# A change to a kernel

A Trainium2 kernel in Tile for eight cores. Each change is traced through the code before it is run; then its result is given, and at the end why.

## The inputs

From the reference program:

~~~python
D_MODEL = 1024
BATCH = 1
SEQ = 512
DEPTH = 1
D_MIX = D_MODEL
D_RNN = D_MIX // 2
RNN_BLOCKS = 8
RNN_BW = D_RNN // RNN_BLOCKS
CONV_W = 4
RG_C = 8.0
D_ATT = D_MIX - D_RNN
HEAD_DIM = 64
N_HEADS = D_ATT // HEAD_DIM
Q_BLOCK = 128
D_FF = 2816
N_IN = 2 * D_RNN + 3 * D_ATT
EPS = 1e-6
kernel_name = "hybrid_rglru_stickbreaking_macaron"
_drawn_inputs = setup_float32
def setup_float32(seed: int = 0) -> dict:
    key = jax.random.key(0)
    ks = jax.random.split(key, 24)
    f32 = jnp.float32
    def nrm(k, shape, scale):
        return jax.random.normal(k, shape, f32) * scale
    def gain(k, n):
        return 1.0 + 0.02 * jax.random.normal(k, (DEPTH, n), f32)
    a_base = jax.random.uniform(ks[13], (DEPTH, D_RNN), f32, 0.9, 0.999)
    s = a_base ** (1.0 / RG_C)
    rg_lambda = jnp.log(s) - jnp.log1p(-s)
    return {
        "x": nrm(ks[0], (BATCH, SEQ, D_MODEL), 1.0),
        "ffn1_norm": gain(ks[1], D_MODEL),
        "ffn1_w_gate": nrm(ks[2], (DEPTH, D_MODEL, D_FF), D_MODEL ** -0.5),
        "ffn1_w_up": nrm(ks[3], (DEPTH, D_MODEL, D_FF), D_MODEL ** -0.5),
        "ffn1_w_down": nrm(ks[4], (DEPTH, D_FF, D_MODEL), D_FF ** -0.5),
        "mix_norm": gain(ks[5], D_MODEL),
        "w_in": nrm(ks[6], (DEPTH, D_MODEL, N_IN), D_MODEL ** -0.5),
        "conv_w": nrm(ks[7], (DEPTH, CONV_W, D_RNN), CONV_W ** -0.5),
        "conv_b": nrm(ks[8], (DEPTH, D_RNN), 0.01),
        "rg_w_a": nrm(ks[9], (DEPTH, RNN_BLOCKS, RNN_BW, RNN_BW), RNN_BW ** -0.5),
        "rg_b_a": nrm(ks[10], (DEPTH, D_RNN), 0.01),
        "rg_w_x": nrm(ks[11], (DEPTH, RNN_BLOCKS, RNN_BW, RNN_BW), RNN_BW ** -0.5),
        "rg_b_x": nrm(ks[12], (DEPTH, D_RNN), 0.01),
        "rg_lambda": rg_lambda,
        "q_norm": gain(ks[14], HEAD_DIM),
        "k_norm": gain(ks[15], HEAD_DIM),
        "rnn_out_norm": gain(ks[16], D_RNN),
        "attn_out_norm": gain(ks[17], D_ATT),
        "w_out": nrm(ks[18], (DEPTH, D_MIX, D_MODEL), D_MIX ** -0.5),
        "ffn2_norm": gain(ks[19], D_MODEL),
        "ffn2_w_gate": nrm(ks[20], (DEPTH, D_MODEL, D_FF), D_MODEL ** -0.5),
        "ffn2_w_up": nrm(ks[21], (DEPTH, D_MODEL, D_FF), D_MODEL ** -0.5),
        "ffn2_w_down": nrm(ks[22], (DEPTH, D_FF, D_MODEL), D_FF ** -0.5),
    }
def setup_float32(seed=0):
    import zlib
    import numpy as np
    out = dict(_drawn_inputs(seed))
    spreads = {}
    factors = {'ffn1_norm': 5.355,
     'mix_norm': 2.892,
     'rg_b_a': 64.0,
     'rg_b_x': 64.0,
     'q_norm': 8.0,
     'k_norm': 8.0,
     'rnn_out_norm': 133.124,
     'attn_out_norm': 137.052,
     'ffn2_norm': 30.559,
     'conv_b': 6.765}
    for name, (base, spread) in spreads.items():
        noise = np.random.default_rng([zlib.crc32(name.encode()), seed]).standard_normal(out[name].shape)
        drawn = base * np.exp(spread * noise) if base else spread * noise
        out[name] = __import__('jax').numpy.asarray(drawn.astype(out[name].dtype))
    for name, factor in factors.items():
        out[name] = (out[name] * factor).astype(out[name].dtype)
    return out
def setup_inputs():
    return {k: jnp.asarray(v).astype(jnp.bfloat16) for k, v in setup_float32(0).items()}
~~~

## The kernel

This version passes the check below.

~~~python
import concourse.bass as bass
import concourse.tile as tile
from concourse import mybir
AF = mybir.ActivationFunctionType
ALU = mybir.AluOpType
BF = mybir.dt.bfloat16
F32 = mybir.dt.float32
HF = mybir.dt.float16
I32 = mybir.dt.int32
G8 = [list(range(8))]
EPS = 1e-6
NEG = -1e30
FCH = ((0, 128), (128, 128), (256, 96))
def input_shard_spec():
    s = ("core_a", "core_b", "hbm")
    col = (None, None, s)
    return {
        "ffn1_w_gate": col,
        "ffn1_w_up": col,
        "ffn1_w_down": (None, s, None),
        "ffn2_w_gate": col,
        "ffn2_w_up": col,
        "ffn2_w_down": (None, s, None),
        "conv_w": col,
        "conv_b": (None, s),
        "rg_w_a": (None, s, None, None),
        "rg_b_a": (None, s),
        "rg_w_x": (None, s, None, None),
        "rg_b_x": (None, s),
        "rg_lambda": (None, s),
    }
def kernel(tc, ins, outs):
    nc = tc.nc
    pid = nc.partition_id()
    out = outs[0][0]
    x = ins["x"][0]
    with tc.sbuf_pool(name="sb", bufs=1) as sb, tc.sbuf_pool(name="wk", bufs=2) as wk, tc.psum_pool(
        name="ps", bufs=8
    ) as pp:
        def S(shape, dt, name, tag=None):
            return sb.tile(shape, dt, name=name, tag=tag or name)
        def W(shape, dt, name, bufs=None):
            return wk.tile(shape, dt, name=name, bufs=bufs) if bufs else wk.tile(shape, dt, name=name)
        def PS(shape, dt=F32):
            return pp.tile(shape, dt, name="ps", tag="ps")
        xt = [S([128, 1024], BF, f"xt{t}") for t in range(4)]
        for t in range(2):
            nc.sync.dma_start(out=xt[t][:], in_=x[128 * t : 128 * t + 128, :])
        vec = S([41, 128], BF, "vec")
        nc.vector.memset(vec[:], 0.0)
        dq = nc.scalar
        dq.dma_start(out=vec[0:8, :], in_=ins["ffn1_norm"].rearrange("o (c p) -> (o c) p", p=128))
        dq.dma_start(out=vec[8:16, :], in_=ins["mix_norm"].rearrange("o (c p) -> (o c) p", p=128))
        dq.dma_start(out=vec[16:24, :], in_=ins["ffn2_norm"].rearrange("o (c p) -> (o c) p", p=128))
        dq.dma_start(out=vec[24:32, 0:64], in_=ins["rnn_out_norm"].rearrange("o (c p) -> (o c) p", p=64))
        dq.dma_start(out=vec[24:32, 64:128], in_=ins["attn_out_norm"].rearrange("o (c p) -> (o c) p", p=64))
        dq.dma_start(out=vec[32:33, 0:64], in_=ins["q_norm"][:, :])
        dq.dma_start(out=vec[32:33, 64:128], in_=ins["k_norm"][:, :])
        dq.dma_start(out=vec[33:37, 0:64], in_=ins["conv_w"][0])
        dq.dma_start(out=vec[37:38, 0:64], in_=ins["conv_b"][:, :])
        dq.dma_start(out=vec[38:39, 0:64], in_=ins["rg_b_a"][:, :])
        dq.dma_start(out=vec[39:40, 0:64], in_=ins["rg_b_x"][:, :])
        dq.dma_start(out=vec[40:41, 0:64], in_=ins["rg_lambda"][:, :])
        def load_ffn(pref):
            wg = S([128, 3, 8, 128], BF, pref + "g")
            wu = S([128, 3, 8, 128], BF, pref + "u")
            wd = S([128, 3, 1024], BF, pref + "d")
            return wg, wu, wd
        def dma_gu(pref, wg, wu, f):
            f0, fn = FCH[f]
            vg = ins[pref + "_w_gate"][0].rearrange("(c p) f -> p c f", p=128)
            vu = ins[pref + "_w_up"][0].rearrange("(c p) f -> p c f", p=128)
            nc.sync.dma_start(out=wg[:, f, :, 0:fn], in_=vg[:, :, f0 : f0 + fn])
            nc.sync.dma_start(out=wu[:, f, :, 0:fn], in_=vu[:, :, f0 : f0 + fn])
        def dma_d(pref, wd):
            v = ins[pref + "_w_down"][0]
            nc.sync.dma_start(out=wd[:, 0:2, :], in_=v[0:256, :].rearrange("(c p) d -> p c d", p=128))
            nc.sync.dma_start(out=wd[0:96, 2, :], in_=v[256:352, :])
        w1 = load_ffn("f1")
        w2 = load_ffn("f2")
        for f in range(3):
            dma_gu("ffn1", w1[0], w1[1], f)
        for t in range(2, 4):
            nc.sync.dma_start(out=xt[t][:], in_=x[128 * t : 128 * t + 128, :])
        dma_d("ffn1", w1[2])
        xo = S([64, 1024], BF, "xo")
        xh = x.rearrange("(h r s) d -> h r s d", h=2, r=8)
        for h in range(2):
            nc.sync.dma_start(
                out=xo[32 * h : 32 * h + 32, :],
                in_=xh[h, bass.ds(pid, 1), :, :].rearrange("o s d -> (o s) d"),
            )
        wi = S([128, 8, 5, 64], BF, "wi")
        w5 = ins["w_in"][0].rearrange("(c p) (g n) -> p c g n", p=128, g=5)
        for g in range(5):
            nc.sync.dma_start(out=wi[:, :, g, :], in_=w5[:, :, g, bass.ds(pid * 64, 64)])
        wax = S([64, 2, 64], BF, "wax")
        nc.sync.dma_start(out=wax[:, 0, :], in_=ins["rg_w_a"][0, 0])
        nc.sync.dma_start(out=wax[:, 1, :], in_=ins["rg_w_x"][0, 0])
        wo = S([128, 8, 1024], BF, "wo")
        nc.sync.dma_start(out=wo[0:64, :, :], in_=ins["w_out"][0, 0:512, :].rearrange("(c p) d -> p c d", p=64))
        nc.sync.dma_start(out=wo[64:128, :, :], in_=ins["w_out"][0, 512:1024, :].rearrange("(c p) d -> p c d", p=64))
        for f in range(3):
            dma_gu("ffn2", w2[0], w2[1], f)
        dma_d("ffn2", w2[2])
        gp = nc.gpsimd
        ident = S([128, 128], BF, "ident")
        identh = S([128, 128], HF, "identh")
        negm = S([128, 128], BF, "negm")
        bones512 = S([128, 2], BF, "bones512")
        ind64 = S([128, 2], BF, "ind64")
        onec = S([128, 1], BF, "onec")
        mhalf = S([128, 4], F32, "mhalf")
        ones32 = S([32, 128], F32, "ones32")
        zer = S([128, 512], F32, "zer")
        gp.memset(ident[:], 0.0)
        gp.affine_select(
            out=ident[:], in_=ident[:], compare_op=ALU.not_equal, fill=1.0, base=0, pattern=[[-1, 128]], channel_multiplier=1
        )
        gp.tensor_copy(identh[:], ident[:])
        gp.memset(mhalf[:], -0.5)
        gp.memset(negm[:], 0.0)
        gp.affine_select(
            out=negm[:], in_=negm[:], compare_op=ALU.is_gt, fill=NEG, base=0, pattern=[[-1, 128]], channel_multiplier=1
        )
        for t_, v_ in ((bones512, 1.0 / 512), (ind64, 1.0 / 64)):
            gp.memset(t_[:], 0.0)
            gp.memset(t_[0:64, 0:1], v_)
            gp.memset(t_[64:128, 1:2], v_)
        gp.memset(onec[:], 1.0 / 1024)
        gp.memset(ones32[:], 1.0)
        gp.memset(zer[:], 0.0)
        vps = PS([128, 48], BF)
        nc.tensor.transpose(vps[:, 0:41], vec[:], ident[0:41, 0:41])
        vc = S([128, 41], F32, "vc")
        nc.vector.tensor_copy(vc[:], vps[:, 0:41])
        gq = S([64, 1], F32, "gq")
        nc.vector.tensor_scalar(gq[:], vc[0:64, 32:33], 0.0625, None, ALU.mult)
        hb = S([64, 2], F32, "hb")
        nc.vector.tensor_scalar(hb[:], vc[0:64, 38:40], 0.5, None, ALU.mult)
        spl = S([64, 1], F32, "spl")
        nc.scalar.activation(out=spl[:], in_=vc[0:64, 40:41], func=AF.Softplus, scale=-1.0)
        c4 = S([64, 1], F32, "c4")
        nc.vector.tensor_scalar(c4[:], spl[:], 4.0, None, ALU.mult)
        nc4 = S([64, 1], F32, "nc4")
        nc.vector.tensor_scalar(nc4[:], spl[:], -4.0, None, ALU.mult)
        dg = S([64, 4, 64], BF, "dg")
        for t in range(4):
            gp.tensor_scalar(dg[:, t, :], ident[0:64, 0:64], vc[0:64, 33 + t : 34 + t], None, ALU.mult)
        def ffn_gu(w, rhs, hT, hsc):
            wg, wu, _ = w
            for f, (f0, fn) in enumerate(FCH):
                g = PS([128, 256])
                u = PS([128, 256])
                for c in range(8):
                    nc.tensor.matmul(g[0:fn, :], lhsT=wg[:, f, c, 0:fn], rhs=rhs(c), start=(c == 0), stop=(c == 7))
                for c in range(8):
                    nc.tensor.matmul(u[0:fn, :], lhsT=wu[:, f, c, 0:fn], rhs=rhs(c), start=(c == 0), stop=(c == 7))
                th = W([128, 256], F32, "th")
                nc.scalar.activation(out=th[0:fn, :], in_=g[0:fn, :], func=AF.Tanh, scale=0.5)
                sg = W([128, 256], F32, "sg")
                nc.vector.scalar_tensor_tensor(
                    out=sg[0:fn, :], in0=th[0:fn, :], scalar=1.0, in1=g[0:fn, :], op0=ALU.add, op1=ALU.mult
                )
                nc.vector.scalar_tensor_tensor(
                    out=hT[0:fn, f, :], in0=sg[0:fn, :], scalar=hsc, in1=u[0:fn, :], op0=ALU.mult, op1=ALU.mult
                )
        def ffn_down_rs(w, hT, tag, dt):
            wd = w[2]
            recs = []
            for pc in range(2):
                snd = S([128, 8, 4, 32], dt, f"snd{tag}{pc}", f"snd{tag[1:]}{pc}")
                rec = S([128, 8, 4, 32], dt, f"rec{tag}{pc}")
                for cp in range(2):
                    d = PS([128, 2, 256])
                    for ci in range(2):
                        c = pc * 4 + cp * 2 + ci
                        for f, (f0, fn) in enumerate(FCH):
                            nc.tensor.matmul(
                                d[:, ci, :],
                                lhsT=wd[0:fn, f, 128 * c : 128 * c + 128],
                                rhs=hT[0:fn, f, :],
                                start=(f == 0),
                                stop=(f == 2),
                            )
                    o_ = snd[:, :, cp * 2 : cp * 2 + 2, :].rearrange("p r c s -> p c r s")
                    i_ = d[:].rearrange("p c (r s) -> p c r s", r=8)
                    if cp == 0:
                        nc.vector.tensor_copy(o_, i_)
                    else:
                        nc.scalar.copy(o_, i_)
                with tc.collective(replica_groups=G8, shared_outs=[rec[:]], sems=1) as cc:
                    (rv,) = cc.sems
                    inc = cc.remote_dma_broadcast_einops(
                        rec[:].rearrange("p r c s -> p r (c s)"),
                        snd[:].rearrange("p r c s -> p r (c s)"),
                        remote_sem=rv,
                        rearrange="R P S F -> S P R F",
                    )
                    cc.wait_inc(rv, inc, acquire=[rec[:]])
                recs.append(rec)
            acc = PS([128, 8, 32])
            for pc in range(2):
                for r in range(8):
                    nc.tensor.matmul(
                        acc[:, 4 * pc : 4 * pc + 4, :], lhsT=ident[:], rhs=recs[pc][:, r, :, :], start=(r == 0), stop=(r == 7)
                    )
            return acc
        def norm_ag(xr_, gcol, tag):
            sq = W([128, 8, 32], BF, "sq")
            nc.vector.tensor_tensor(out=sq[:], in0=xr_[:], in1=xr_[:], op=ALU.mult)
            xg = W([128, 8, 32], F32, "xg")
            gp.tensor_tensor(
                out=xg[:], in0=xr_[:], in1=vc[:, gcol : gcol + 8].unsqueeze(2).to_broadcast([128, 8, 32]), op=ALU.mult
            )
            ss = PS([32, 1])
            for c in range(8):
                nc.tensor.matmul(ss[:], lhsT=sq[:, c, :], rhs=onec[:], start=(c == 0), stop=(c == 7))
            e = W([32, 1], F32, "e32")
            nc.vector.tensor_scalar(e[:], ss[:], EPS, None, ALU.add)
            r1 = W([32, 1], F32, "r32")
            gp.tensor_tensor(out=r1[:], in0=e[:], in1=mhalf[0:32, 0:1], op=ALU.pow)
            dr = W([32, 32], F32, "dr32")
            nc.vector.tensor_scalar(dr[:], ident[0:32, 0:32], r1[:], None, ALU.mult)
            r = PS([128, 32])
            nc.tensor.matmul(r[:], lhsT=ones32[:], rhs=dr[:], start=True, stop=True)
            xn = S([128, 8, 32], HF, f"xn{tag}")
            nc.vector.tensor_tensor(out=xn[:], in0=xg[:], in1=r[:].unsqueeze(1).to_broadcast([128, 8, 32]), op=ALU.mult)
            xa = S([128, 8, 8, 32], HF, f"xa{tag}")
            gather(xa[:].rearrange("p r c s -> p r (c s)"), xn[:].rearrange("p c s -> p (c s)"), xa[:])
            return xa
        def gather(o_, i_, whole):
            with tc.collective(replica_groups=G8, shared_outs=[whole], sems=1) as cc:
                (rv,) = cc.sems
                inc = cc.remote_dma_broadcast_einops(o_, i_, remote_sem=rv, repeat="R P F -> S P R F")
                cc.wait_inc(rv, inc, acquire=[whole])
        xT = [S([128, 8, 256], HF, f"xT{h}") for h in range(2)]
        junk = S([128, 1024], BF, "junk")
        ssx = S([128, 4], F32, "ssx")
        def prep_x(h):
            for t in (2 * h, 2 * h + 1):
                nc.scalar.activation(out=junk[:], in_=xt[t][:], func=AF.Square, accum_out=ssx[:, t : t + 1])
                rr = W([128, 1], F32, "rr")
                rq = W([128, 1], F32, "rq")
                nc.vector.tensor_scalar(rq[:], ssx[:, t : t + 1], 1.0 / 1024, EPS, ALU.mult, ALU.add)
                gp.tensor_tensor(out=rr[:], in0=rq[:], in1=mhalf[:, 0:1], op=ALU.pow)
                xs = W([128, 1024], HF, "xs")
                nc.vector.tensor_scalar(xs[:], xt[t][:], rr[:], None, ALU.mult)
                for cq in range(2):
                    tp = PS([128, 4, 128], HF)
                    for ci in range(4):
                        c = cq * 4 + ci
                        nc.tensor.transpose(tp[:, ci, :], xs[:, 128 * c : 128 * c + 128], identh[:])
                    for ci in range(4):
                        c = cq * 4 + ci
                        dst = xT[h][:, c, (t % 2) * 128 : (t % 2) * 128 + 128]
                        if ci % 2 == 0:
                            nc.vector.tensor_scalar(dst, tp[:, ci, :], vc[:, c : c + 1], None, ALU.mult)
                        else:
                            nc.scalar.activation(out=dst, in_=tp[:, ci, :], func=AF.Copy, scale=vc[:, c : c + 1])
        x1 = [S([128, 8, 32], F32, f"x1{h}") for h in range(2)]
        x2 = [S([128, 8, 32], F32, f"x2{h}") for h in range(2)]
        xoT = S([128, 8, 64], BF, "xoT")
        hT1 = [S([128, 3, 256], HF, f"hT1{h}") for h in range(2)]
        hT2 = [S([128, 3, 256], BF, f"hT2{h}") for h in range(2)]
        xbuf = S([64, 515], HF, "xbuf")
        nc.vector.memset(xbuf[:, 0:3], 0.0)
        kT = S([64, 512], HF, "kT")
        qT = S([64, 512], HF, "qT")
        vS = S([128, 4, 64], HF, "vS")
        Sx = [S([128, 513], F32, f"Sx{t}") for t in range(2)]
        gp.memset(Sx[1][:, 512:513], 1.0)
        hst = S([64, 512], F32, "hst")
        ysnd = [S([128, 8, 32], BF, f"ysnd{h}") for h in range(2)]
        yrec = [S([128, 8, 32], BF, f"yrec{h}") for h in range(2)]
        def mixer(h, xa):
            s0 = 256 * h
            pq = PS([128, 256])
            px = PS([128, 256])
            for c in range(8):
                nc.tensor.matmul(pq[:], lhsT=wi[:, c, 2:4, :], rhs=xa[:, :, c, :], start=(c == 0), stop=(c == 7))
            for c in range(8):
                nc.tensor.matmul(px[:], lhsT=wi[:, c, 0:2, :], rhs=xa[:, :, c, :], start=(c == 0), stop=(c == 7))
            pv = PS([64, 256])
            for c in range(8):
                nc.tensor.matmul(pv[:], lhsT=wi[:, c, 4, :], rhs=xa[:, :, c, :], start=(c == 0), stop=(c == 7))
            vT = W([64, 256], HF, "vT")
            nc.scalar.copy(vT[:], pv[:])
            pvt = PS([128, 2, 64], HF)
            for t in range(2):
                nc.tensor.transpose(pvt[:, t, :], vT[:, 128 * t : 128 * t + 128], identh[0:64, 0:64])
            nc.vector.tensor_copy(vS[:, 2 * h : 2 * h + 2, :], pvt[:])
            sqk = W([128, 256], BF, "sqk")
            nc.scalar.activation(out=sqk[:], in_=pq[:], func=AF.Square)
            st = PS([128, 2, 2])
            for t in range(2):
                nc.tensor.matmul(st[:, t, :], lhsT=sqk[:, 128 * t : 128 * t + 128], rhs=ind64[:], start=True, stop=True)
            e4 = W([128, 4], F32, "e4")
            nc.vector.tensor_scalar(e4[:], st[:].rearrange("p t a -> p (t a)"), EPS, None, ALU.add)
            rst = W([128, 2, 2], F32, "rst")
            gp.tensor_tensor(out=rst[:].rearrange("p t a -> p (t a)"), in0=e4[:], in1=mhalf[:], op=ALU.pow)
            rkw = W([128, 2, 64], HF, "rkw")
            nc.vector.tensor_copy(rkw[:], rst[:, :, 1:2].to_broadcast([128, 2, 64]))
            rkb = PS([64, 256])
            for t in range(2):
                nc.tensor.matmul(rkb[:, 128 * t : 128 * t + 128], lhsT=rkw[:, t, :], rhs=identh[:], start=True, stop=True)
            kg = W([64, 256], F32, "kg")
            nc.scalar.activation(out=kg[:], in_=pq[64:128, :], func=AF.Copy, scale=vc[64:128, 32:33])
            nc.vector.tensor_scalar(qT[:, s0 : s0 + 256], pq[0:64, :], gq[:], None, ALU.mult)
            nc.vector.tensor_tensor(out=kT[:, s0 : s0 + 256], in0=kg[:], in1=rkb[:], op=ALU.mult)
            ya = PS([128, 256])
            for t in range(2):
                i = 2 * h + t
                n = 128 * (i + 1)
                z = PS([128, 512])
                nc.tensor.matmul(
                    z[:, 0:n], lhsT=qT[:, 128 * i : 128 * i + 128], rhs=kT[:, 0:n], start=True, stop=False, skip_group_check=True
                )
                nc.tensor.matmul(
                    z[:, n - 128 : n], lhsT=ident[:], rhs=negm[:], start=False, stop=True, skip_group_check=True
                )
                P_ = W([128, 512], F32, "P_")
                nc.scalar.activation(out=P_[:, 0:n], in_=z[:, 0:n], func=AF.Tanh, scale=rst[:, t, 0:1])
                nc.vector.tensor_scalar(P_[:, 0:n], P_[:, 0:n], -0.5, 0.5, ALU.mult, ALU.add)
                nc.vector.tensor_tensor_scan(
                    out=Sx[t][:, 0:n][:, ::-1],
                    data0=P_[:, 0:n][:, ::-1],
                    data1=zer[:, 0:n],
                    initial=1.0,
                    op0=ALU.mult,
                    op1=ALU.add,
                )
                if n < 512:
                    nc.vector.memset(Sx[t][:, n : n + 1], 1.0)
                w_ = W([128, 512], HF, "w_")
                nc.vector.tensor_tensor(out=w_[:, 0:n], in0=Sx[t][:, 1 : n + 1], in1=Sx[t][:, 0:n], op=ALU.subtract)
                wp = PS([128, 4, 128], HF)
                for j in range(i + 1):
                    nc.tensor.transpose(wp[:, j, :], w_[:, 128 * j : 128 * j + 128], identh[:])
                wT = W([128, 4, 128], HF, "wT")
                nc.scalar.copy(wT[:, 0 : i + 1, :], wp[:, 0 : i + 1, :])
                for j in range(i + 1):
                    nc.tensor.matmul(
                        ya[64:128, 128 * t : 128 * t + 128], lhsT=vS[:, j, :], rhs=wT[:, j, :], start=(j == 0), stop=(j == i)
                    )
            nc.vector.tensor_copy(ysnd[h][64:128, :, :], ya[64:128, :].rearrange("p (r s) -> p r s", r=8))
            nc.vector.tensor_copy(xbuf[:, 3 + s0 : 3 + s0 + 256], px[0:64, :])
            gt = W([64, 256], F32, "gt", bufs=1)
            nc.scalar.copy(gt[:], px[64:128, :])
            pc = PS([64, 256])
            for t in range(4):
                nc.tensor.matmul(pc[:], lhsT=dg[:, t, :], rhs=xbuf[:, s0 + t : s0 + t + 256], start=(t == 0), stop=(t == 3))
            xc = W([64, 256], HF, "xc", bufs=1)
            nc.vector.tensor_scalar(xc[:], pc[:], vc[0:64, 37:38], None, ALU.add)
            pg = PS([64, 2, 256])
            for k in range(2):
                nc.tensor.matmul(pg[:, k, :], lhsT=wax[:, k, :], rhs=xc[:], start=True, stop=True)
            tr = W([64, 256], F32, "tr", bufs=1)
            ti = W([64, 256], F32, "ti", bufs=1)
            nc.scalar.activation(out=tr[:], in_=pg[:, 0, :], func=AF.Tanh, bias=hb[:, 0:1], scale=0.5)
            nc.scalar.activation(out=ti[:], in_=pg[:, 1, :], func=AF.Tanh, bias=hb[:, 1:2], scale=0.5)
            tt = W([64, 256], F32, "tt", bufs=1)
            nc.scalar.activation(out=tt[:], in_=tr[:], func=AF.Tanh, bias=c4[:], scale=c4[:])
            aa = W([64, 256], F32, "aa", bufs=1)
            nc.scalar.activation(out=aa[:], in_=tr[:], func=AF.Exp, bias=nc4[:], scale=nc4[:])
            a2 = W([64, 256], F32, "a2", bufs=1)
            nc.scalar.activation(out=a2[:], in_=aa[:], func=AF.Square)
            vv = W([64, 256], F32, "vv", bufs=1)
            nc.vector.scalar_tensor_tensor(out=vv[:], in0=a2[:], scalar=1.0, in1=tt[:], op0=ALU.add, op1=ALU.mult)
            yy = W([64, 256], F32, "yy", bufs=1)
            nc.vector.tensor_scalar(yy[:].bitcast(I32), vv[:].bitcast(I32), -0.5, 1597463007.0, ALU.mult, ALU.add)
            mm = W([64, 256], F32, "mm", bufs=1)
            n1 = W([64, 256], F32, "n1", bufs=1)
            for it in range(2):
                nc.vector.tensor_tensor(out=mm[:], in0=yy[:], in1=vv[:], op=ALU.mult)
                nc.vector.scalar_tensor_tensor(out=n1[:], in0=mm[:], scalar=-0.5, in1=yy[:], op0=ALU.mult, op1=ALU.mult)
                o_, m_ = (yy, yy) if it == 0 else (mm, mm)
                nc.vector.scalar_tensor_tensor(out=o_[:], in0=n1[:], scalar=1.5, in1=m_[:], op0=ALU.add, op1=ALU.mult)
            ix = W([64, 256], F32, "ix", bufs=1)
            nc.vector.scalar_tensor_tensor(out=ix[:], in0=ti[:], scalar=1.0, in1=xc[:], op0=ALU.add, op1=ALU.mult)
            bb = W([64, 256], F32, "bb", bufs=1)
            nc.vector.scalar_tensor_tensor(out=bb[:], in0=mm[:], scalar=0.5, in1=ix[:], op0=ALU.mult, op1=ALU.mult)
            nc.vector.tensor_tensor_scan(
                out=hst[:, s0 : s0 + 256],
                data0=aa[:],
                data1=bb[:],
                initial=(0.0 if h == 0 else hst[:, s0 - 1 : s0]),
                op0=ALU.mult,
                op1=ALU.add,
            )
            s2 = W([64, 256], F32, "s2", bufs=1)
            nc.scalar.activation(out=s2[:], in_=gt[:], func=AF.Square, scale=0.044715**0.5)
            pcu = W([64, 256], F32, "pcu", bufs=1)
            nc.vector.scalar_tensor_tensor(out=pcu[:], in0=s2[:], scalar=1.0, in1=gt[:], op0=ALU.add, op1=ALU.mult)
            thg = W([64, 256], F32, "thg", bufs=1)
            nc.scalar.activation(out=thg[:], in_=pcu[:], func=AF.Tanh, scale=0.7978845608028654)
            gg = W([64, 256], F32, "gg", bufs=1)
            nc.vector.scalar_tensor_tensor(out=gg[:], in0=thg[:], scalar=1.0, in1=gt[:], op0=ALU.add, op1=ALU.mult)
            nc.vector.scalar_tensor_tensor(
                out=ysnd[h][0:64, :, :],
                in0=gg[:].rearrange("p (r s) -> p r s", r=8),
                scalar=0.5,
                in1=hst[:, s0 : s0 + 256].rearrange("p (r s) -> p r s", r=8),
                op0=ALU.mult,
                op1=ALU.mult,
            )
            with tc.collective(replica_groups=G8, shared_outs=[yrec[h][:]], sems=1) as cc:
                (rv,) = cc.sems
                inc = cc.remote_dma_broadcast_einops(
                    yrec[h][:], ysnd[h][:], remote_sem=rv, rearrange="R P S F -> S P R F"
                )
                cc.wait_inc(rv, inc, acquire=[yrec[h][:]])
        def wout(h):
            y = yrec[h]
            sq = W([128, 8, 32], BF, "sqy")
            nc.vector.tensor_tensor(out=sq[:], in0=y[:], in1=y[:], op=ALU.mult)
            yg = W([128, 8, 32], F32, "yg")
            gp.tensor_tensor(
                out=yg[:], in0=y[:], in1=vc[:, 24:32].unsqueeze(2).to_broadcast([128, 8, 32]), op=ALU.mult
            )
            ss = PS([32, 2])
            for c in range(8):
                nc.tensor.matmul(ss[:], lhsT=sq[:, c, :], rhs=bones512[:], start=(c == 0), stop=(c == 7))
            e = W([32, 2], F32, "e2")
            nc.vector.tensor_scalar(e[:], ss[:], EPS, None, ALU.add)
            r1 = W([32, 2], F32, "r2")
            gp.tensor_tensor(out=r1[:], in0=e[:], in1=mhalf[0:32, 0:2], op=ALU.pow)
            r = PS([128, 32])
            dr = W([32, 2, 32], F32, "dr2")
            for k in range(2):
                nc.vector.tensor_scalar(dr[:, k, :], ident[0:32, 0:32], r1[:, k : k + 1], None, ALU.mult)
                nc.tensor.matmul(r[64 * k : 64 * k + 64, :], lhsT=ones32[:, 0:64], rhs=dr[:, k, :], start=True, stop=True)
            yn = W([128, 8, 32], HF, "yn")
            nc.vector.tensor_tensor(out=yn[:], in0=yg[:], in1=r[:].unsqueeze(1).to_broadcast([128, 8, 32]), op=ALU.mult)
            po = PS([128, 8, 32])
            for c in range(8):
                for R in range(8):
                    nc.tensor.matmul(
                        po[:, c, :], lhsT=wo[:, R, 128 * c : 128 * c + 128], rhs=yn[:, R, :], start=(R == 0), stop=(R == 7)
                    )
            nc.vector.tensor_tensor(out=x2[h][:], in0=po[:], in1=x1[h][:], op=ALU.add)
        xa1 = [None, None]
        xa2 = [None, None]
        for h in range(2):
            prep_x(h)
            ffn_gu(w1, lambda c: xT[h][:, c, :], hT1[h], 1.0 / 64)
            if h == 0:
                tp = PS([128, 8, 64], BF)
                for c in range(8):
                    nc.tensor.transpose(tp[:, c, :], xo[:, 128 * c : 128 * c + 128], ident[0:64, 0:64])
                nc.vector.tensor_copy(xoT[:], tp[:])
            acc = ffn_down_rs(w1, hT1[h], f"a{h}", HF)
            nc.vector.scalar_tensor_tensor(
                out=x1[h][:], in0=acc[:], scalar=16.0, in1=xoT[:, :, 32 * h : 32 * h + 32], op0=ALU.mult, op1=ALU.add
            )
            xa1[h] = norm_ag(x1[h], 8, f"m{h}")
            mixer(h, xa1[h])
            wout(h)
            xa2[h] = norm_ag(x2[h], 16, f"f{h}")
        for h in range(2):
            ffn_gu(w2, lambda c: xa2[h][:, :, c, :], hT2[h], 1.0)
            acc = ffn_down_rs(w2, hT2[h], f"b{h}", BF)
            x3 = W([128, 2, 4, 32], BF, "x3")
            fp = PS([128, 2, 128], BF)
            for k in range(2):
                nc.vector.scalar_tensor_tensor(
                    out=x3[:, k, :, :], in0=acc[:, k::2, :], scalar=0.25, in1=x2[h][:, k::2, :], op0=ALU.mult, op1=ALU.add
                )
                nc.tensor.transpose(fp[:, k, :], x3[:, k, :, :], ident[:])
            fin = S([128, 256], BF, f"fin{h}")
            nc.scalar.copy(fin[:], fp[:].rearrange("p k d -> p (k d)"))
            fall = S([128, 8, 256], BF, f"fall{h}", f"xT{h}")
            gather(fall[:], fin[:], fall[:])
            ov = out[256 * h : 256 * h + 256, :].rearrange("(r s) (c e) -> c s r e", r=8, c=4)
            for c in range(4):
                eng = nc.sync if c % 2 == 0 else nc.scalar
                eng.dma_start(
                    out=ov[c], in_=fall[32 * c : 32 * c + 32, :, :]
                )
~~~

## The check

Each version is built for the chip and then run in the instruction-level simulator with its race detector on. The run must end, and the outputs must be finite and agree with the reference within bounds. A version can fail by a data race, a semaphore race, a deadlock, NaN or inf, wrong values, a read of memory that it has not written, or a refusal by the build. The simulator fills memory that was never written with NaN and refuses most reads of bytes that still belong to an earlier tile. Tile gives a tile its slot at its first write; tiles of one tag take their slots in the order in which the code first writes them, while other ready work may be reordered; a deadlock over slots is found when the kernel is built.

## Change 1, to the kernel above

~~~diff
--- before.py
+++ after.py
@@ -31,7 +31,7 @@
     }
 def kernel(tc, ins, outs):
     nc = tc.nc
-    pid = nc.partition_id()
+    pid = nc.sync.partition_id()
     out = outs[0][0]
     x = ins["x"][0]
     with tc.sbuf_pool(name="sb", bufs=1) as sb, tc.sbuf_pool(name="wk", bufs=2) as wk, tc.psum_pool(
@@ -43,66 +43,74 @@
             return wk.tile(shape, dt, name=name, bufs=bufs) if bufs else wk.tile(shape, dt, name=name)
         def PS(shape, dt=F32):
             return pp.tile(shape, dt, name="ps", tag="ps")
+        ld = nc.sync.dma_start
         xt = [S([128, 1024], BF, f"xt{t}") for t in range(4)]
-        for t in range(2):
-            nc.sync.dma_start(out=xt[t][:], in_=x[128 * t : 128 * t + 128, :])
         vec = S([41, 128], BF, "vec")
         nc.vector.memset(vec[:], 0.0)
-        dq = nc.scalar
-        dq.dma_start(out=vec[0:8, :], in_=ins["ffn1_norm"].rearrange("o (c p) -> (o c) p", p=128))
-        dq.dma_start(out=vec[8:16, :], in_=ins["mix_norm"].rearrange("o (c p) -> (o c) p", p=128))
-        dq.dma_start(out=vec[16:24, :], in_=ins["ffn2_norm"].rearrange("o (c p) -> (o c) p", p=128))
-        dq.dma_start(out=vec[24:32, 0:64], in_=ins["rnn_out_norm"].rearrange("o (c p) -> (o c) p", p=64))
-        dq.dma_start(out=vec[24:32, 64:128], in_=ins["attn_out_norm"].rearrange("o (c p) -> (o c) p", p=64))
-        dq.dma_start(out=vec[32:33, 0:64], in_=ins["q_norm"][:, :])
-        dq.dma_start(out=vec[32:33, 64:128], in_=ins["k_norm"][:, :])
-        dq.dma_start(out=vec[33:37, 0:64], in_=ins["conv_w"][0])
-        dq.dma_start(out=vec[37:38, 0:64], in_=ins["conv_b"][:, :])
-        dq.dma_start(out=vec[38:39, 0:64], in_=ins["rg_b_a"][:, :])
-        dq.dma_start(out=vec[39:40, 0:64], in_=ins["rg_b_x"][:, :])
-        dq.dma_start(out=vec[40:41, 0:64], in_=ins["rg_lambda"][:, :])
-        def load_ffn(pref):
-            wg = S([128, 3, 8, 128], BF, pref + "g")
-            wu = S([128, 3, 8, 128], BF, pref + "u")
-            wd = S([128, 3, 1024], BF, pref + "d")
-            return wg, wu, wd
-        def dma_gu(pref, wg, wu, f):
-            f0, fn = FCH[f]
-            vg = ins[pref + "_w_gate"][0].rearrange("(c p) f -> p c f", p=128)
-            vu = ins[pref + "_w_up"][0].rearrange("(c p) f -> p c f", p=128)
-            nc.sync.dma_start(out=wg[:, f, :, 0:fn], in_=vg[:, :, f0 : f0 + fn])
-            nc.sync.dma_start(out=wu[:, f, :, 0:fn], in_=vu[:, :, f0 : f0 + fn])
-        def dma_d(pref, wd):
+        def load_x(t):
+            ld(out=xt[t][:], in_=x[128 * t : 128 * t + 128, :])
+        def tiles_ffn(pref):
+            return S([128, 8, 352], BF, pref + "g"), S([128, 8, 352], BF, pref + "u"), S([128, 3, 1024], BF, pref + "d")
+        def load_gu(pref, w, q):
+            v = ins[pref + ("_w_gate", "_w_up")[q % 2]][0].rearrange("(c p) f -> p c f", p=128)
+            c0 = 4 * (q // 2)
+            return ld(out=w[q % 2][:, c0 : c0 + 4, :], in_=v[:, c0 : c0 + 4, :])
+        def load_d(pref, w, q):
             v = ins[pref + "_w_down"][0]
-            nc.sync.dma_start(out=wd[:, 0:2, :], in_=v[0:256, :].rearrange("(c p) d -> p c d", p=128))
-            nc.sync.dma_start(out=wd[0:96, 2, :], in_=v[256:352, :])
-        w1 = load_ffn("f1")
-        w2 = load_ffn("f2")
-        for f in range(3):
-            dma_gu("ffn1", w1[0], w1[1], f)
-        for t in range(2, 4):
-            nc.sync.dma_start(out=xt[t][:], in_=x[128 * t : 128 * t + 128, :])
-        dma_d("ffn1", w1[2])
+            if q == 0:
+                return ld(out=w[2][:, 0:2, :], in_=v[0:256, :].rearrange("(c p) d -> p c d", p=128))
+            return ld(out=w[2][0:96, 2, :], in_=v[256:352, :])
+        def load_wo(q):
+            v = ins["w_out"][0, 512 * (q % 2) : 512 * (q % 2) + 512, :].rearrange("(c p) d -> p c d", p=64)
+            c0 = 4 * (q // 2)
+            return ld(out=wo[64 * (q % 2) : 64 * (q % 2) + 64, c0 : c0 + 4, :], in_=v[:, c0 : c0 + 4, :])
+        def after(d, *insts):
+            for i in insts:
+                tc.add_manual_dep(
+                    d.ins,
+                    i.ins.name,
+                    mybir.DependencyInfo(mybir.DependencyClass.Sync, mybir.DependencyReason.DATA),
+                    reason="load order",
+                )
+        w1 = tiles_ffn("f1")
+        w2 = tiles_ffn("f2")
+        wi = S([128, 8, 5, 64], BF, "wi")
+        wo = S([128, 8, 1024], BF, "wo")
+        wax = S([64, 2, 64], BF, "wax")
         xo = S([64, 1024], BF, "xo")
+        load_x(0)
+        load_x(1)
+        load_gu("ffn1", w1, 0)
+        ld(out=vec[0:8, :], in_=ins["ffn1_norm"].rearrange("o (c p) -> (o c) p", p=128))
+        load_gu("ffn1", w1, 1)
+        ld(out=vec[8:16, :], in_=ins["mix_norm"].rearrange("o (c p) -> (o c) p", p=128))
+        ld(out=vec[16:24, :], in_=ins["ffn2_norm"].rearrange("o (c p) -> (o c) p", p=128))
+        load_gu("ffn1", w1, 2)
+        ld(out=vec[24:32, 0:64], in_=ins["rnn_out_norm"].rearrange("o (c p) -> (o c) p", p=64))
+        ld(out=vec[24:32, 64:128], in_=ins["attn_out_norm"].rearrange("o (c p) -> (o c) p", p=64))
+        load_gu("ffn1", w1, 3)
+        ld(out=vec[32:33, 0:64], in_=ins["q_norm"][:, :])
+        ld(out=vec[32:33, 64:128], in_=ins["k_norm"][:, :])
+        ld(out=vec[33:37, 0:64], in_=ins["conv_w"][0])
+        load_x(2)
+        load_x(3)
+        ld(out=vec[37:38, 0:64], in_=ins["conv_b"][:, :])
+        ld(out=vec[38:39, 0:64], in_=ins["rg_b_a"][:, :])
+        load_d("ffn1", w1, 0)
+        ld(out=vec[39:40, 0:64], in_=ins["rg_b_x"][:, :])
+        ld(out=vec[40:41, 0:64], in_=ins["rg_lambda"][:, :])
+        load_d("ffn1", w1, 1)
         xh = x.rearrange("(h r s) d -> h r s d", h=2, r=8)
         for h in range(2):
-            nc.sync.dma_start(
-                out=xo[32 * h : 32 * h + 32, :],
-                in_=xh[h, bass.ds(pid, 1), :, :].rearrange("o s d -> (o s) d"),
-            )
-        wi = S([128, 8, 5, 64], BF, "wi")
+            ld(out=xo[32 * h : 32 * h + 32, :], in_=xh[h, bass.ds(pid, 1), :, :].rearrange("o s d -> (o s) d"))
         w5 = ins["w_in"][0].rearrange("(c p) (g n) -> p c g n", p=128, g=5)
-        for g in range(5):
-            nc.sync.dma_start(out=wi[:, :, g, :], in_=w5[:, :, g, bass.ds(pid * 64, 64)])
-        wax = S([64, 2, 64], BF, "wax")
-        nc.sync.dma_start(out=wax[:, 0, :], in_=ins["rg_w_a"][0, 0])
-        nc.sync.dma_start(out=wax[:, 1, :], in_=ins["rg_w_x"][0, 0])
-        wo = S([128, 8, 1024], BF, "wo")
-        nc.sync.dma_start(out=wo[0:64, :, :], in_=ins["w_out"][0, 0:512, :].rearrange("(c p) d -> p c d", p=64))
-        nc.sync.dma_start(out=wo[64:128, :, :], in_=ins["w_out"][0, 512:1024, :].rearrange("(c p) d -> p c d", p=64))
-        for f in range(3):
-            dma_gu("ffn2", w2[0], w2[1], f)
-        dma_d("ffn2", w2[2])
+        for g in (2, 3, 0, 1, 4):
+            ld(out=wi[:, :, g, :], in_=w5[:, :, g, bass.ds(pid * 64, 64)])
+        ld(out=wax[:, 0, :], in_=ins["rg_w_a"][0, 0])
+        ld(out=wax[:, 1, :], in_=ins["rg_w_x"][0, 0])
+        late = [lambda q=q: load_wo(q) for q in range(4)]
+        late += [lambda q=q: load_gu("ffn2", w2, q) for q in range(4)]
+        late += [lambda q=q: load_d("ffn2", w2, q) for q in range(2)]
         gp = nc.gpsimd
         ident = S([128, 128], BF, "ident")
         identh = S([128, 128], HF, "identh")
@@ -130,34 +138,39 @@
         gp.memset(onec[:], 1.0 / 1024)
         gp.memset(ones32[:], 1.0)
         gp.memset(zer[:], 0.0)
-        vps = PS([128, 48], BF)
-        nc.tensor.transpose(vps[:, 0:41], vec[:], ident[0:41, 0:41])
         vc = S([128, 41], F32, "vc")
-        nc.vector.tensor_copy(vc[:], vps[:, 0:41])
+        g1c = S([128, 8], F32, "g1c")
+        vps0 = PS([128, 8], BF)
+        nc.tensor.transpose(vps0[:], vec[0:8, :], ident[0:8, 0:8])
+        nc.vector.tensor_copy(g1c[:], vps0[:])
+        def param_cols():
+            vps = PS([128, 48], BF)
+            nc.tensor.transpose(vps[:, 0:41], vec[:], ident[0:41, 0:41])
+            nc.vector.tensor_copy(vc[:], vps[:, 0:41])
+            nc.vector.tensor_scalar(gq[:], vc[0:64, 32:33], 0.0625, None, ALU.mult)
+            nc.vector.tensor_scalar(hb[:], vc[0:64, 38:40], 0.5, None, ALU.mult)
+            nc.scalar.activation(out=spl[:], in_=vc[0:64, 40:41], func=AF.Softplus, scale=-1.0)
+            nc.vector.tensor_scalar(c4[:], spl[:], 4.0, None, ALU.mult)
+            nc.vector.tensor_scalar(nc4[:], spl[:], -4.0, None, ALU.mult)
+            for t in range(4):
+                gp.tensor_scalar(dg[:, t, :], ident[0:64, 0:64], vc[0:64, 33 + t : 34 + t], None, ALU.mult)
         gq = S([64, 1], F32, "gq")
-        nc.vector.tensor_scalar(gq[:], vc[0:64, 32:33], 0.0625, None, ALU.mult)
         hb = S([64, 2], F32, "hb")
-        nc.vector.tensor_scalar(hb[:], vc[0:64, 38:40], 0.5, None, ALU.mult)
         spl = S([64, 1], F32, "spl")
-        nc.scalar.activation(out=spl[:], in_=vc[0:64, 40:41], func=AF.Softplus, scale=-1.0)
         c4 = S([64, 1], F32, "c4")
-        nc.vector.tensor_scalar(c4[:], spl[:], 4.0, None, ALU.mult)
         nc4 = S([64, 1], F32, "nc4")
-        nc.vector.tensor_scalar(nc4[:], spl[:], -4.0, None, ALU.mult)
         dg = S([64, 4, 64], BF, "dg")
-        for t in range(4):
-            gp.tensor_scalar(dg[:, t, :], ident[0:64, 0:64], vc[0:64, 33 + t : 34 + t], None, ALU.mult)
-        def ffn_gu(w, rhs, hT, hsc):
+        def ffn_gu(w, rhs, hT, hsc, loads=()):
             wg, wu, _ = w
             for f, (f0, fn) in enumerate(FCH):
                 g = PS([128, 256])
                 u = PS([128, 256])
                 for c in range(8):
-                    nc.tensor.matmul(g[0:fn, :], lhsT=wg[:, f, c, 0:fn], rhs=rhs(c), start=(c == 0), stop=(c == 7))
+                    nc.tensor.matmul(g[0:fn, :], lhsT=wg[:, c, f0 : f0 + fn], rhs=rhs(c), start=(c == 0), stop=(c == 7))
                 for c in range(8):
-                    nc.tensor.matmul(u[0:fn, :], lhsT=wu[:, f, c, 0:fn], rhs=rhs(c), start=(c == 0), stop=(c == 7))
+                    nc.tensor.matmul(u[0:fn, :], lhsT=wu[:, c, f0 : f0 + fn], rhs=rhs(c), start=(c == 0), stop=(c == 7))
                 th = W([128, 256], F32, "th")
-                nc.scalar.activation(out=th[0:fn, :], in_=g[0:fn, :], func=AF.Tanh, scale=0.5)
+                m_ = nc.scalar.activation(out=th[0:fn, :], in_=g[0:fn, :], func=AF.Tanh, scale=0.5)
                 sg = W([128, 256], F32, "sg")
                 nc.vector.scalar_tensor_tensor(
                     out=sg[0:fn, :], in0=th[0:fn, :], scalar=1.0, in1=g[0:fn, :], op0=ALU.add, op1=ALU.mult
@@ -165,6 +178,8 @@
                 nc.vector.scalar_tensor_tensor(
                     out=hT[0:fn, f, :], in0=sg[0:fn, :], scalar=hsc, in1=u[0:fn, :], op0=ALU.mult, op1=ALU.mult
                 )
+                for l_ in loads[2 * f : 2 * f + 2]:
+                    after(l_(), m_)
         def ffn_down_rs(w, hT, tag, dt):
             wd = w[2]
             recs = []
@@ -251,13 +266,12 @@
                     for ci in range(4):
                         c = cq * 4 + ci
                         nc.tensor.transpose(tp[:, ci, :], xs[:, 128 * c : 128 * c + 128], identh[:])
-                    for ci in range(4):
-                        c = cq * 4 + ci
-                        dst = xT[h][:, c, (t % 2) * 128 : (t % 2) * 128 + 128]
-                        if ci % 2 == 0:
-                            nc.vector.tensor_scalar(dst, tp[:, ci, :], vc[:, c : c + 1], None, ALU.mult)
-                        else:
-                            nc.scalar.activation(out=dst, in_=tp[:, ci, :], func=AF.Copy, scale=vc[:, c : c + 1])
+                    nc.vector.tensor_tensor(
+                        out=xT[h][:, 4 * cq : 4 * cq + 4, (t % 2) * 128 : (t % 2) * 128 + 128],
+                        in0=tp[:],
+                        in1=g1c[:, 4 * cq : 4 * cq + 4].unsqueeze(2).to_broadcast([128, 4, 128]),
+                        op=ALU.mult,
+                    )
         x1 = [S([128, 8, 32], F32, f"x1{h}") for h in range(2)]
         x2 = [S([128, 8, 32], F32, f"x2{h}") for h in range(2)]
         xoT = S([128, 8, 64], BF, "xoT")
@@ -291,7 +305,7 @@
                 nc.tensor.transpose(pvt[:, t, :], vT[:, 128 * t : 128 * t + 128], identh[0:64, 0:64])
             nc.vector.tensor_copy(vS[:, 2 * h : 2 * h + 2, :], pvt[:])
             sqk = W([128, 256], BF, "sqk")
-            nc.scalar.activation(out=sqk[:], in_=pq[:], func=AF.Square)
+            gate_ld[h] = nc.scalar.activation(out=sqk[:], in_=pq[:], func=AF.Square)
             st = PS([128, 2, 2])
             for t in range(2):
                 nc.tensor.matmul(st[:, t, :], lhsT=sqk[:, 128 * t : 128 * t + 128], rhs=ind64[:], start=True, stop=True)
@@ -440,11 +454,13 @@
                     )
             nc.vector.tensor_tensor(out=x2[h][:], in0=po[:], in1=x1[h][:], op=ALU.add)
         xa1 = [None, None]
+        gate_ld = [None, None]
         xa2 = [None, None]
         for h in range(2):
             prep_x(h)
-            ffn_gu(w1, lambda c: xT[h][:, c, :], hT1[h], 1.0 / 64)
+            ffn_gu(w1, lambda c: xT[h][:, c, :], hT1[h], 1.0 / 64, loads=late[0:4] if h else ())
             if h == 0:
+                param_cols()
                 tp = PS([128, 8, 64], BF)
                 for c in range(8):
                     nc.tensor.transpose(tp[:, c, :], xo[:, 128 * c : 128 * c + 128], ident[0:64, 0:64])
@@ -455,6 +471,9 @@
             )
             xa1[h] = norm_ag(x1[h], 8, f"m{h}")
             mixer(h, xa1[h])
+            if h == 0:
+                for l_ in late[4:]:
+                    after(l_(), gate_ld[0])
             wout(h)
             xa2[h] = norm_ag(x2[h], 16, f"f{h}")
         for h in range(2):
~~~

### Trace

1. Hunks in order.
   - `pid` now comes from `nc.sync`.
   - The loads are rewritten around `ld`. `w1`/`w2` gate and up tiles become `[128, 8, 352]`. `wi`, `wo`, `wax` and `xo` are declared earlier. `w_out` and `ffn2` loads become lambdas in `late`, with an `after` helper.
   - `vps0` and `g1c` are new, and the `vc` work moves into `param_cols()`.
   - `ffn_gu` takes `loads`, indexes weights as `[:, c, f0 : f0 + fn]`, and calls lambdas after each chunk.
   - `prep_x` uses one `tensor_tensor` on `tp` and `g1c`.
   - `mixer` stores `gate_ld[h]`.
   - The main loop passes `late[0:4]` when `h` is true, calls `param_cols()` at h=0, and runs `late[4:]` after `mixer(0)`.

2. `pid`: is it used on an engine other than sync? The uses are `xh[h, bass.ds(pid, 1), ...]` and `w5[:, :, g, bass.ds(pid * 64, 64)]`, both issued through `ld = nc.sync.dma_start`. No other printed line names `pid`. Closed.

3. Gate and up loads. q=0 gives gate, c 0..3; q=1 up, c 0..3; q=2 gate, c 4..7; q=3 up, c 4..7. The source view `(c p) f -> p c f` over 1024 x 352 gives `[128, 8, 352]`, so each slice is `[128, 4, 352]`. The reads take columns 0:128, 128:256, 256:352 for c 0..7. All 8 x 352 elements of both tiles are written before `ffn_gu(w1, ...)`. For `w1[2]`, chunk 2 is written on rows 0:96 and read as `wd[0:fn, f, ...]` with fn = 96. Closed.

4. Space: each gate or up tile goes from 3·8·128·2 = 6144 to 8·352·2 = 5632 bytes per partition, four tiles, so 2048 bytes less; `g1c` adds a small tile. Growth is negative; nothing to sum.

5. `vec`: the memset covers all 41 rows, then each load writes its rows. `vps0` reads `vec[0:8, :]` with `ident[0:8, 0:8]`; the load `vec[0:8, :]` is traced earlier, and `ident` is written by `gp.memset` and `affine_select` above it. The output is `[128, 8]` BF, the input's dtype, in PSUM, eight elements wide, an even count with unit step. The Trainium skill (PSUM page) says a 2-byte transpose writes pairs as 4-byte words, and each lands at its own address in such a run. `g1c` then holds `ffn1_norm` as `[p, c]`, what `vc[:, 0:8]` held.

6. `prep_x`: `in0=tp[:]` is fp16 PSUM, `in1=g1c[:, 4*cq : 4*cq+4]` broadcast over 128 from SBUF, and the output is fp16 SBUF. There is one PSUM tensor input, within the Trainium skill's limit of one for VectorE. For cq=1 it reads g1c columns 4..7 and writes `xT` c 4..7. All shapes are `[128, 4, 128]`. Closed.

7. `param_cols()`: are `gq`, `hb`, `spl`, `c4`, `nc4` and `dg` bound when it runs? They are assigned just after the definition, and the call comes later in the loop at h=0, after the first `ffn_gu`. That `ffn_gu` reads no `vc`, and `prep_x` no longer does. The first `vc` read is `vc[:, gcol : gcol + 8]` in `norm_ag`, after the call. The `vec` rows 8..40 are all loaded by then in trace order. Closed.

8. `gate_ld`: the list is bound before the loop that calls `mixer`, so `gate_ld[h] = nc.scalar.activation(...)` finds it. `late[4:]` holds four `load_gu("ffn2", ...)` and two `load_d("ffn2", ...)`. They are traced in iteration h=0, and `w2` is first read by `ffn_gu(w2, ...)` in the second loop. Its coverage is that of step 3. Closed.

9. `late[0:4]`: which lambdas are these? `late = [lambda q=q: load_wo(q) for q in range(4)]` comes first, so entries 0..3 are the four `w_out` loads. q=0 writes `wo[0:64, 0:4]`, q=1 `wo[64:128, 0:4]`, q=2 `wo[0:64, 4:8]`, q=3 `wo[64:128, 4:8]`. Together they cover `wo` fully. The default argument fixes q per lambda, so no late-binding mistake.

10. When do they run? The call passes `loads=late[0:4] if h else ()`.
    - Trip h=0: `loads` is `()`, so `for l_ in loads[2 * f : 2 * f + 2]` runs zero times for f = 0, 1, 2. No `wo` load is traced.
    - Trip h=1: f=0 calls entries 0 and 1, f=1 calls entries 2 and 3, f=2 none.

    Is `wo` read before h=1? The order inside trip h=0 is `prep_x(0)`, `ffn_gu`, `param_cols`, `ffn_down_rs`, `norm_ag`, `mixer(0, xa1[0])`, the `late[4:]` loads, then `wout(h)` with h=0. That call emits `lhsT=wo[:, R, 128 * c : 128 * c + 128]` for c 0..7 and R 0..7: 64 matmuls over the whole of `wo`.

11. Does any other line write `wo` before those matmuls? The old lines `nc.sync.dma_start(out=wo[0:64, :, :], ...)` and `out=wo[64:128, :, :]` are deleted. `wo = S([128, 8, 1024], BF, "wo")` only declares the tile. The loads at the head fill `wi`, `wax`, `xo`, `vec`, `xt` and `w1`. `late[4:]` touches `w2` only. Nothing writes `wo` before the first 64 reads.

12. Could the scheduler put the h=1 loads ahead of `wout(0)`? Tile derives dependences from the traced access order: a later write to bytes an earlier instruction reads is a write-after-read, so the loads must follow the matmuls of `wout(0)`. The manual edge ties each load to a Tanh of `ffn_gu` in trip h=1, and does not move it ahead of those reads. A tile also receives its slot at its first write, which here comes after its first use.

13. How does that show? The first matmul of `wout(0)` reads a tile with no earlier writer. The direct description is a read of unwritten memory. If it were let through, simulator memory is NaN there, so `po`, `x2[0]` and the output would be NaN; that is a consequence, met later than the read.

14. Remaining: the order `(2, 3, 0, 1, 4)` of `wi` loads still covers all five groups, and `wax` is loaded whole. The manual edges run from a load to an activation traced before it in each use, and the activation reads PSUM filled from other tiles; no cycle is visible from the printed lines.

15. Weighing: the weight layout, gain columns, parameter move and ffn2 loads close. The `w_out` loads do not: they are attached to the second trip while `wout(0)` consumes `wo` in the first. This is fixed by trace order on every schedule. The forecast is a failure by a read of memory never written, with NaN the next likeliest report.

Verdict before the run: it reads memory that it has not written, or goes out of bounds (chance of passing: 3 in 100).

### Result

The version read memory that it had not written, or went out of bounds.

~~~text
concourse.bass_interp.WorkerFailure: Worker process crashed during simulation: 2 (exit code 1), 3 (exit code 1), 4 (exit code 1), 5 (exit code 1), 6 (exit code 1), 7 (exit code 1), 8 (exit code 1)
Worker 2 raised RuntimeError: Attempt to read data for sbuf tensor wo_118 (id: 18) accessed memory that's uninitialized
(The other workers' errors are in this exception's `raised`, and on stderr.)
~~~

## Trying a fix

Steps 10 and 11 found this fault: the message's `wo_118`, read uninitialized on worker 2, is the tile `wo` that `wout(0)` reads. The conditional in `loads=late[0:4] if h else ()` selects the wrong trip; the four `load_wo` calls belong in trip 0.

~~~diff
--- before.py
+++ after.py
@@ -459,5 +459,5 @@
         for h in range(2):
             prep_x(h)
-            ffn_gu(w1, lambda c: xT[h][:, c, :], hT1[h], 1.0 / 64, loads=late[0:4] if h else ())
+            ffn_gu(w1, lambda c: xT[h][:, c, :], hT1[h], 1.0 / 64, loads=() if h else late[0:4])
             if h == 0:
                 param_cols()
~~~

In trip 0 the first two chunks issue all four `load_wo` parts, filling `wo` before `wout(0)`, and trip 1 reuses it. Each load is tied to a Tanh traced before it that needs only earlier loads, so no cycle appears. No tile is added. The remaining risk is a fault that the stopped run hid, in the manual edges or the later `w2` loads; both traced clean, so a pass is likely. Chance of passing: 93 in 100.

The patched version passed the check.

The run confirms the cure: all of `wo` is written in trip 0 before `wout(0)` reads it, and the check passes, though the patched version was not run on a chip. The only deferral given up is that of the `wo` loads to trip 1, which could not hold. The block that issues `late[4:]` after `mixer(h, xa1[h])` at h=0 also precedes `wout(h)` and could have carried them; no run tested that placement.

## Why change 1 failed

A matmul's read of a tile needs a writer of those bytes traced before it. A load traced later on the same bytes is ordered behind the read, so no schedule fills the tile in time. The rule comes from the code's trace order and from the message. Before the change, the two loads `out=wo[0:64, :, :]` and `out=wo[64:128, :, :]` at the head of the kernel protected these reads.

A chip would be harmed too: nothing writes `wo` before `wout(0)`, so the matmuls multiply whatever SBUF holds, and half 0 of the output comes out wrong (not run).

The trace in hindsight. The forecast was right, and steps 9 to 11 decided it. Step 12 correctly ruled out rescue by scheduling. Two details were wrong and changed nothing. Step 7 puts the first read of `vc` in `norm_ag`, but `param_cols()` itself reads `vc[0:64, 32:33]` right after it writes `vc`. Step 13 names the first matmul of `wout(0)`, but the matmuls into `ss` and `r` come first and do not read `wo`; the fault is at the first matmul into `po`. Checked again: 6144 against 5632 bytes with 2048 saved over four tiles, 352 columns as 128, 128 and 96, and the coverage by q hold. Step 14's look for a cycle was limited to the printed lines; the patched version keeps the `late[4:]` edges as they were, moves those of `late[0:4]` to trip 0 and passes, which settles that doubt for these placements only. Step 13's NaN was a conditional consequence, and the read was refused first.

To carry over. When weight loads are deferred into callbacks run on chosen loop trips, list which entries each trip calls and find the first trip that reads each buffer: the loads of the bytes that a read takes must be traced before that read.
